# A change to a kernel

A Trainium2 kernel in Tile. Each change is traced through the code before it is run; then its result is given, and at the end why.

## The inputs

From the reference program:

~~~python
D_MODEL = 1024
BATCH = 1
SEQ = 512
DEPTH = 1
CHUNK = 64
N_HEADS_A = 4
HEAD_DIM_A = 64
WIDTH_A = N_HEADS_A * 2 * HEAD_DIM_A
Q_BLOCK = 128
N_HEADS_B = 8
HEAD_DIM_B = 64
WIDTH_B = N_HEADS_B * HEAD_DIM_B
N_PREV_CHUNKS = 8
REL_CLIP = 128
IN_COLS = 3 * WIDTH_A + 3 * WIDTH_B + 2 * D_MODEL
N_EXPERTS = 32
TOP_K = 4
D_FF = 1024
SWIGLU_ALPHA = 1.702
SWIGLU_LIMIT = 7.0
EXPERT_BLOCK = 128
DEEPNORM_ALPHA = (2 * DEPTH) ** 0.25
DEEPNORM_BETA = (8 * DEPTH) ** -0.25
LN_EPS = 1e-5
HEAD_DIM = D_MODEL // 16
NSA_HEADS = 6
NSA_KV_GROUPS = 2
NSA_HPG = NSA_HEADS // NSA_KV_GROUPS
CMP_BLOCK = 32
CMP_STRIDE = 16
CMP_HIDDEN = 2 * HEAD_DIM
SLC_BLOCK = 64
SLC_TOPN = 16
WINDOW = 512
NSA_QBLOCK = 64
FORCE_BONUS = 1000.0
NEG_BIG = -1e30
LB_FLOOR = 1e-30
SB_HEADS = 4
SB_QBLOCK = 128
HG_HEADS = 6
HG_KDIM = HEAD_DIM
HG_VDIM = HEAD_DIM
HG_CHUNK = 64
NUM_BUCKETS = 32
MAX_DISTANCE = 128
D_NSA = NSA_HEADS * HEAD_DIM
D_KV = NSA_KV_GROUPS * HEAD_DIM
D_SB = SB_HEADS * HEAD_DIM
def setup_inputs(seed=0):
    out = dict(first_inputs(seed))
    for name, value in second_inputs(seed + 1).items():
        if name != "x":
            out[name + "_2"] = value
    return out
def setup_inputs(seed=0):
    import zlib
    import numpy as np
    out = dict(_drawn_inputs(seed))
    spreads = {}
    factors = {'b_gate': 8.0,
     'lambda_q1': 24.477,
     'lambda_k1': 3.869,
     'lambda_q2': 4.906,
     'lambda_k2': 6.718,
     'subln_w': 5.452,
     'rel_bias': 8.0,
     'w_branch_b': 3.459,
     'b_router': 8.0,
     'b_exp_in': 8.0,
     'b_exp_out': 8.0,
     'cmp_pos_2': 8.0,
     'w_ck1_2': 5.547,
     'w_ck2_2': 5.529,
     'hg_norm_w_2': 5.943,
     'rel_bias_2': 5.089,
     'ln_b_2': 2.667}
    for name, (base, spread) in spreads.items():
        noise = np.random.default_rng([zlib.crc32(name.encode()), seed]).standard_normal(out[name].shape)
        drawn = base * np.exp(spread * noise) if base else spread * noise
        out[name] = jnp.asarray(drawn.astype(out[name].dtype))
    for name, factor in factors.items():
        out[name] = (out[name] * factor).astype(out[name].dtype)
    return out
~~~

## The kernel

This version passes the check below. Parts that the changes do not touch are left out, as marked.

~~~python
from contextlib import ExitStack
import numpy as np
import concourse.bacc as bacc
import concourse.bass as bass
import concourse.mybir as mybir
import concourse.tile as tile
from concourse._compat import with_exitstack
from concourse.bass_utils import run_bass_kernel_spmd
F32 = mybir.dt.float32
FR = mybir.dt.float32r
BF = mybir.dt.bfloat16
I32 = mybir.dt.int32
U32 = mybir.dt.uint32
AF = mybir.ActivationFunctionType
OP = mybir.AluOpType
AX = mybir.AxisListType
NEG = -1.0e30
ALPHA = 2.0 ** 0.25
NS, NH = 17, 10
LL = 6, 1
CE = 24
LP = 1
SM = 4
XO = "g0123"
MA, ME, MP, MV = 8, 14, 24, 34
HO, HI = 6, 3
W2 = 25
L2 = 1, 1
WC = 3
PV = (0,)
YS = ()
QT = "S"
MB = 0
SE = 12
PG = ()
FI = -1
RP = 1
HP = 50
F1, F2, F3 = "svpbqc", "h", "z"
WS, WN, WZ = 34, 78, 50
ZO = 3, 0, 1, 4, 2
FL, FS, FB = 9, 2, 0
AE = 29
RQ, LQ, S2 = 0, 0, 1
PO = (0, 1, 8, 12)
HK = (4, 5)
GE = 2
NL = "aAzZxyvw"
CH = "zZ"
P2 = 0
PB = 0
LE = 1
PS = (3,)
HF = 160
GX = 10
OL, OS, OL2, OS2, OE = 1, 1, 6, 0, 20
PK = [(k, i) for k in range(3) for i in range(4) if k < 2 or i]
GMAX = 7.0 * (1.0 + float(np.tanh(7.0 * 0.851)))
def f(ap):
    return ap.bitcast(F32)
def mix_in(main, fill, nm, nf):
    i = j = 0
    for _ in main:
        i += 1
        while j * nm < i * nf:
            j += 1
            if next(fill, 1):
                break
    for _ in fill:
        pass
def weave(*gs):
    gs = [[0.0, 1.0 / n, g] for g, n in gs]
    while gs:
        x = min(gs, key=lambda x: x[0])
        x[0] += x[1]
        if next(x[2], 1):
            gs.remove(x)
        else:
            yield
class K:
    def __init__(self, tc, ctx, a, out, dbg):
        self.tc, self.nc, self.a, self.out, self.dbg = tc, tc.nc, a, out, dbg
        E = ctx.enter_context
        self.const = E(tc.tile_pool(name="const", bufs=1))
        self.S = E(tc.tile_pool(name="S", bufs=NS))
        self.W = E(tc.tile_pool(name="W", bufs=2))
        self.P = E(tc.tile_pool(name="P", bufs=2, space=bass.MemoryType.PSUM))
        self.D = E(tc.tile_pool(name="D", bufs=1, space=bass.MemoryType.DRAM))
        self.n = self.nsc = 0
        self.ws_init()
    def uid(self, s):
        self.n += 1
        return f"{s}_{self.n}"
    def slot(self, shape, dt=FR, name="s", tag=None):
        small = tag == "H" if tag else int(np.prod(shape[1:])) <= 1024
        return self.S.tile(shape, dt, name=self.uid(name), tag="H" if small else "S", bufs=NH if small else NS)
    def ps(self, shape, tag, bufs):
        return self.P.tile(shape, F32, name=self.uid(tag), tag=tag, bufs=bufs)
    def mm(self, shape=(128, 512)):
        return self.ps(list(shape), "mm", 4)
    def tp(self, shape=(128, 4, 128)):
        return self.ps(list(shape), "tp", 2)
    def sc(self, shape=(128, 512)):
        return self.ps(list(shape), "sc", 2)
    def scm(self):
        self.nsc += 1
        return self.mm() if SM and self.nsc % SM == 0 else self.sc()
    def w(self, shape, dt, tag, bufs=2):
        return self.W.tile(shape, dt, name=self.uid(tag), tag=tag, bufs=bufs)
    def mm3(self, out, l, r, start, stop, **kw):
        (lh, ll), (rh, rl) = l, r
        mm = self.nc.tensor.matmul
        mm(out, lh, rh, start=start, stop=False, **kw)
        mm(out, lh, rl, start=False, stop=False, **kw)
        mm(out, ll, rh, start=False, stop=stop, **kw)
    def mm3s(self, ops, start, stop):
        for x, y in ((0, 0), (0, 1), (1, 0)):
            for out, l, r in ops:
                self.nc.tensor.matmul(out, l[x], r[y], start=start and x == y, stop=stop and x == 1)
    def split(self, src, hi, lo, scale=1.0, eng=None):
        nc = self.nc
        nc.scalar.activation(hi, src, AF.Copy, scale=scale)
        if scale == 1.0:
            (eng or nc.vector).tensor_tensor(lo, src, f(hi), op=OP.subtract)
        else:
            nc.vector.scalar_tensor_tensor(lo, src, scale, f(hi), op0=OP.mult, op1=OP.subtract)
    def ws_init(self):
        self.plan, self.raws, self.ready = [], [], []
        self.ws_ld = self.ws_sp = self.ws_used = 0
        self.look_l, self.look_s = 2, 1
        self.ws_cap = self.moe_at = 1 << 30
    def ws_add(self, shape, *pieces, joint=False, extra=False):
        self.plan.append((shape, pieces, joint, extra))
    def ws_cols(self, w, c0, n):
        w3 = w.rearrange("(k p) c -> p k c", p=128)[:, :, c0:c0 + n]
        self.ws_add([128, w3.shape[1], n], (lambda r: r, w3))
    def ws_pump(self, nl, ns):
# ... lines 138 to 146 left out
        while self.ws_sp < min(ns, self.ws_ld):
# ... lines 148 to 158 left out
            self.ws_sp += 1
    def ws_get(self):
        i = self.ws_used
        self.ws_used += 1
        self.ws_pump(i + 1 + self.look_s + self.look_l, i + 1 + self.look_s)
        r = self.ready[i]
        self.ready[i] = None
        return r
    def gb(self, g, b):
        t = self.slot([128, 2, 1024], F32, "gb")
        for i, n in enumerate((g, b)):
            ap = self.a[n]
            self.nc.sync.dma_start(t[:, i, :], bass.AP(tensor=ap.tensor, offset=ap.offset, ap=[[0, 128], [1, 1024]]))
        return t[:, 0, :], t[:, 1, :]
    def consts(self):
        nc, c = self.nc, self.const
        t = self.w([128, 512], I32, "s")
        nc.gpsimd.iota(t[:, :128], pattern=[[1, 128]], base=0, channel_multiplier=-1)
        self.ident = c.tile([128, 128], F32, name="ident")
        nc.vector.tensor_scalar(self.ident, t[:, :128], 0.0, None, op0=OP.is_equal)
        self.ones = c.tile([128, 128], F32, name="ones")
        nc.vector.memset(self.ones, 1.0)
        self.eps = c.tile([128, 1], F32, name="eps")
        nc.vector.memset(self.eps, 1e-5)
        self.mhalf = c.tile([128, 8], F32, name="mhalf")
        nc.vector.memset(self.mhalf, -0.5)
    def dists(self):
        nc = self.nc
        self.dist = self.slot([128, 512], F32, "dist")
        t2 = self.w([128, 512], I32, "s")
        nc.gpsimd.iota(t2, pattern=[[1, 512]], base=-384, channel_multiplier=-1)
        nc.scalar.activation(self.dist, t2, AF.Abs)
    def ln(self, x, g, b, out, kind, pool=1):
# ... lines 192 to 209 left out
        for i, sl in enumerate(sls):
            nc.scalar.activation(out[:, sl], x[:, sl], AF.Identity, scale=r[:, 1:2], bias=r[:, 2:3])
            nc.vector.tensor_tensor(out[:, sl], out[:, sl], g[:, sl], op=OP.mult)
            (nc.gpsimd if i < pool else nc.vector).tensor_tensor(out[:, sl], out[:, sl], b[:, sl], op=OP.add)
    def transp(self, src, i, hi, lo):
        nc = self.nc
        for g in range(2):
            tp = self.tp()
            for k in range(4):
                nc.tensor.transpose(tp[:, k, :], src[:, (4 * g + k) * 128:(4 * g + k + 1) * 128], self.ident)
            self.split(tp, hi[g][:, :, i * 128:(i + 1) * 128], lo[g][:, :, i * 128:(i + 1) * 128])
    def block1(self):
# ... lines 222 to 225 left out
        xT = [xs[i // 2][:, i % 2, :] for i in range(4)]
# ... lines 227 to 234 left out
        def gate_cols(n):
            jj, t, x = n // 4, n // 2 % 2, n % 2
            self.ws_cols(w_in, 3072 + t * 1024 + jj * 256 + 128 * x, 128)
# ... lines 238 to 262 left out
        hd = self.D.tile([512, 1024], F32, name="hd")
# ... lines 264 to 271 left out
        def proj_t(ps, w, c):
            for k in range(8):
                self.mm3(ps, (w[0][:, k, c:c + 128], w[1][:, k, c:c + 128]), rt(k), k == 0, k == 7)
                yield
# ... lines 276 to 297 left out
        def scores(qk, i, biases):
            kl = (i + 1) * 128
            sc = [self.sc() for _ in range(2)]
            q = slice(i * 128, i * 128 + 128)
            ps = [slice(0, 64), slice(64, 128)]
            self.mm3s([(sc[s][:, :kl], (qk[p, 0, 0, q], qk[p, 0, 1, q]), (qk[p, 1, 0, :kl], qk[p, 1, 1, :kl]))
                       for s, p in enumerate(ps)], True, True)
            return [self.softmax_exp(sc[s], kl, biases[s][:, 512 - kl:]) for s in range(2)]
# ... lines 306 to 314 left out
            def finish(i, p0):
                self.pT(p0, i, aT[:, i, :])
                yield
                self.pv(o, i, lambda kt: vt[:, kt, vc], aT[:, i, :])
# ... lines 319 to 357 left out
            def finish(i, ps):
                for s, p0 in enumerate(ps):
                    self.pT(p0, i, aTs[s][:, i, :])
                yield
                for s in range(2):
                    self.pv(o[64 * s:64 * s + 64], i, lambda kt: vt[:, kt, vc[s]], aTs[s][:, i, :])
                    yield
# ... lines 365 to 380 left out
        def gate(n):
            jj, t, x = n // 4, n // 2 % 2, n % 2
            if n % 4 == 0:
                gts[jj] = self.slot([128, 2, 2, 512], F32, "gt")
            ps = self.mm()
            yield from proj_t(ps, self.ws_get(), 0)
            j = 8 * t + 2 * jj + x
            nc.scalar.activation(gts[jj][:, t, x, :], ps, AF.Tanh, scale=0.5, bias=hbg[:, j:j + 1])
# ... lines 389 to 409 left out
        def fill(u):
            if u < 7:
                yield from unit_proj(u + 1)
            for n in range(u, GX if u == 7 else u + 1):
                yield from gate(n)
# ... lines 415 to 426 left out
        for _ in first:
# ... lines 428 to 432 left out
        sub = c.tile([128, 1], F32, name="sub")
        nc.scalar.dma_start(sub, a["subln_w"].rearrange("(p o) -> p o", o=1))
        bgate = c.tile([128, 16], F32, name="bgate")
        nc.scalar.dma_start(bgate, a["b_gate"])
        lamj = self.w([128, 512], F32, "s")[:, :64]
        lams = c.tile([128, 4], F32, name="lams")
# ... lines 439 to 442 left out
        nlam = c.tile([128, 1], F32, name="nlam")
        nc.vector.scalar_tensor_tensor(nlam, lams[:, 1:2], -0.2, lams[:, 0:1], op0=OP.add, op1=OP.subtract)
        nc.vector.tensor_scalar(sub, sub, 0.8, None, op0=OP.mult)
        hbg = c.tile([128, 16], F32, name="hbg")
        nc.vector.tensor_scalar(hbg, bgate, 0.5, None, op0=OP.mult)
        for u in range(8):
            if u == 2:
                rbd = self.D.tile([128, 8, 384], F32, name="rbd")
                nrb0 = c.tile([128, 8], F32, name="nrb0")
# ... lines 452 to 487 left out
        h1d = self.D.tile([512, 1024], F32, name="h1d")
        self.h1d = h1d
        def sink(i, h1):
            if not S2:
                yield
            tk = slice(128 * i, 128 * i + 128)
            nc.scalar.dma_start(h1d[tk, :], h1)
            if self.dbg == "h1":
                nc.sync.dma_start(self.out[tk, :], h1)
            self.route_t(i, h1)
            if S2:
                yield
            self.route(i)
        hs = [self.slot([128, 1024], F32, "hr") for _ in range(4)]
        self.out_proj(mTh, mTl, hd, hs, "ln1_g", "ln1_b", sink, "aA")
    def moe_plan(self):
        a = self.a
        self.moe_at = len(self.plan)
        def w_in(e):
            for k in range(8):
                n = 1024 if e == 0 and k in HK else 2048
                for c in range(0, 2048, n):
                    self.ws_add([128, n], (lambda r: r, a["w_exp_in"][e, k * 128:(k + 1) * 128, c:c + n]),
                                extra=n == 1024)
        def w_out(e):
            for k in range(4):
                self.ws_add([128, 2, 1024], (lambda r: r, a["w_exp_out"][e, k * 256:(k + 1) * 256, :]
                                             .rearrange("(k p) c -> p k c", p=128)))
        for e in range(31):
            w_in(e)
            if e:
                w_out(e - 1)
        w_out(30)
        w_in(31)
        w_out(31)
    def moe_consts(self):
# ... lines 524 to 526 left out
        self.br = c.tile([128, 32], F32, name="br")
        ap = a["b_router"]
        nc.scalar.dma_start(self.br, bass.AP(tensor=ap.tensor, offset=ap.offset, ap=[[0, 128], [1, 32]]))
        it = self.w([128, 512], I32, "s")
        nc.gpsimd.iota(it[:, :128], pattern=[[1, 128]], base=1, channel_multiplier=0)
        self.iota1 = c.tile([128, 128], F32, name="iota1")
        nc.vector.tensor_copy(self.iota1, it[:, :128])
        self.iota32 = c.tile([128, 32], F32, name="iota32")
        nc.vector.tensor_scalar(self.iota32, self.iota1[:, :32], -1.0, None, op0=OP.add)
        it = self.w([128, 512], I32, "s")
        nc.gpsimd.iota(it[:, :128], pattern=[[1, 128]], base=0, channel_multiplier=-1)
        self.tri = c.tile([128, 128], BF, name="tri")
        nc.vector.tensor_scalar(self.tri, it[:, :128], 0.0, None, op0=OP.is_gt)
        self.onesb = c.tile([128, 128], BF, name="onesb")
        nc.vector.memset(self.onesb, 1.0)
        self.pidx = c.tile([128, 1], F32, name="pidx")
        nc.vector.tensor_scalar(self.pidx, it[:, 0:1], -1.0, None, op0=OP.mult)
        self.pbig = c.tile([128, 1], F32, name="pbig")
        nc.vector.tensor_scalar(self.pbig, self.pidx, 4096.0, None, op0=OP.add)
        self.pidx1 = c.tile([128, 1], F32, name="pidx1")
        nc.vector.tensor_scalar(self.pidx1, self.pidx, 1.0, None, op0=OP.add)
        e64 = c.tile([64, 32], FR, name="e64")
        for i in range(2):
            sl = slice(32 * i, 32 * i + 32)
            nc.vector.tensor_copy(e64[sl, :], self.ident[sl, sl])
        self.e64 = e64
        self.selb = c.tile([128, 4, 32], BF, name="selb")
        self.posm = c.tile([128, 4, 32], F32, name="posm")
        self.V = c.tile([128, 4, 32, 6], BF, name="V")
        for i in range(4):
            nc.vector.memset(self.V[:, i, :, 1], 128.0 * i - 4096.0)
        self.gate_in, self.hx = {}, {}
        self.G = c.tile([128, 4, 32], F32, name="G")
        self.ybuf = self.D.tile([2048, 1024], F32, name="ybuf")
        self.identb = c.tile([128, 128], BF, name="identb")
        nc.vector.tensor_copy(self.identb, self.ident)
    def oh4(self, ixf):
        oh = self.w([128, 4, 32], F32, "oh4", 1)
        self.nc.vector.tensor_tensor(oh, self.iota32[:, None, :].to_broadcast([128, 4, 32]),
                                     ixf[:, :, None].to_broadcast([128, 4, 32]), op=OP.is_equal)
        return oh
    def route_t(self, i, h1):
        nc = self.nc
        hx = self.hx[i] = self.slot([128, 8, 128], F32, "hx")
        for g in range(2):
            tp = self.tp()
            for k in range(4):
                nc.tensor.transpose(tp[:, k, :], h1[:, (4 * g + k) * 128:(4 * g + k + 1) * 128], self.ident)
            nc.scalar.copy(hx[:, 4 * g:4 * g + 4, :], tp)
    def route(self, i):
        nc, hx = self.nc, self.hx.pop(i)
        ps = self.sc()
        for k in range(8):
            nc.tensor.matmul(ps[:, :32], hx[:, k, :], self.wr[:, k, :], start=k == 0, stop=k == 7)
# ... lines 581 to 584 left out
        ix = self.w([128, 8], U32, "ix")
# ... lines 586 to 588 left out
        oh = self.oh4(ixf)
# ... lines 590 to 601 left out
    def gates_of(self, i):
        nc = self.nc
        mx, ixf = self.gate_in.pop(i)
        nm = self.w([128, 1], F32, "nm")
        nc.vector.tensor_scalar(nm, mx[:, 0:1], -1.0, None, op0=OP.mult)
        g4 = self.w([128, 4], F32, "g4")
        sm = self.w([128, 1], F32, "gsm")
        nc.scalar.activation(g4, mx[:, 0:4], AF.Exp, bias=nm, accum_out=sm)
        nc.vector.reciprocal(sm, sm)
        nc.vector.tensor_scalar(g4, g4, sm, None, op0=OP.mult)
        oh = self.oh4(ixf)
        nc.vector.tensor_tensor(oh, oh, g4[:, :, None].to_broadcast([128, 4, 32]), op=OP.mult)
        nc.vector.tensor_reduce(out=self.G[:, i, :], in_=oh.rearrange("p j e -> p e j"), axis=AX.X, op=OP.add)
        self.split3(self.G[:, i, :], self.V[:, i, :, 3:6])
    def split3(self, src, dst):
        nc = self.nc
        r = self.w([128, 32], F32, "sp3")[:, :src.shape[1]]
        nc.vector.tensor_copy(dst[:, :, 0], src)
        nc.vector.tensor_tensor(r, src, dst[:, :, 0], op=OP.subtract)
        nc.vector.tensor_copy(dst[:, :, 1], r)
        nc.vector.tensor_tensor(dst[:, :, 2], r, dst[:, :, 1], op=OP.subtract)
    def moe_bias(self):
        nc, a = self.nc, self.a
        self.bin = self.slot([64, 2048], FR, "bin")
        for c in range(2):
            sl = slice(1024 * c, 1024 * c + 1024)
            raw = self.slot([64, 1024], F32, "braw")
            for i in range(2):
                nc.gpsimd.dma_start(raw[32 * i:32 * i + 32, :], a["b_exp_in"][:, sl])
            nc.scalar.activation(self.bin[:, sl], raw, AF.Copy)
            nc.vector.tensor_tensor(raw[32:64, :], raw[32:64, :], f(self.bin[32:64, sl]), op=OP.subtract)
            nc.scalar.activation(self.bin[32:64, sl], raw[32:64, :], AF.Copy)
    def moe_xg(self):
        xg = self.slot([128, 2, 1024], F32, "xg")
        self.xg = [xg[:, i, :] for i in range(2)]
        for x in self.xg:
            self.nc.gpsimd.memset(x, 0.0)
    def plane_zero(self):
        nc = self.nc
        z = self.slot([128, 1024], F32, "z0")
        nc.gpsimd.memset(z, 0.0)
        for i in range(4):
            nc.scalar.dma_start(self.ybuf[1536 + 128 * i:1664 + 128 * i, :], z)
    def acc_load(self):
        nc = self.nc
        self.acc = [self.slot([128, 2, 1024], F32, "acc") for _ in range(2)]
        bout = self.slot([32, 1024], F32, "bout")
        nc.gpsimd.dma_start(bout, self.a["b_exp_out"])
        for i in range(4):
            nc.gpsimd.dma_start(self.acc[i // 2][:, i % 2, :], self.h1d[128 * i:128 * i + 128, :])
        return bout
    def acc_bias(self, bout):
        nc = self.nc
        for i in range(4):
            tp = self.tp()
            nc.tensor.transpose(tp[:32, 0, :], self.G[:, i, :], self.ident)
            gT = self.w([32, 128], F32, "gT", 1)
            nc.scalar.copy(gT, tp[:32, 0, :])
            for n in range(2):
                pb = self.sc()
                nsl = slice(512 * n, 512 * n + 512)
                nc.tensor.matmul(pb, gT, bout[:, nsl], start=True, stop=True)
                av = self.acc[i // 2][:, i % 2, nsl]
                nc.vector.scalar_tensor_tensor(av, av, ALPHA, pb, op0=OP.mult, op1=OP.add)
    def onehot(self, e):
        oh = self.w([128, 4, 128], BF, "oh", 1)
        self.nc.vector.tensor_tensor(oh, self.iota1[:, None, :].to_broadcast([128, 4, 128]),
                                     self.posm[:, :, e:e + 1].to_broadcast([128, 4, 128]), op=OP.is_equal)
        return oh
    def moe_index(self, e, gates=True):
        oh, V = self.onehot(e), [self.V[:, i, e, :] for i in range(4)]
        return self.slots_of(oh, V), self.gates_at(oh, V) if gates else None
    def slots_of(self, oh, V):
        nc = self.nc
        ps = self.tp()
        for i in range(4):
            nc.tensor.matmul(ps[:, 0, :3], oh[:, i, :], V[i][:, 0:3], start=i == 0, stop=i == 3)
        ixf = self.w([128, 2], F32, "sxf")
        nc.vector.tensor_reduce(out=ixf[:, 1:2], in_=ps[:, 0, 0:3], axis=AX.X, op=OP.add)
        nc.vector.tensor_reduce(out=ixf[:, 0:1], in_=ps[:, 0, 0:2], axis=AX.X, op=OP.add)
        ix = self.w([128, 2], I32, "sx", 6)
        nc.vector.tensor_scalar(ix, ixf, self.pbig, None, op0=OP.add)
        return ix.bitcast(U32)
    def gates_at(self, oh, V):
        nc = self.nc
        ps = self.tp()
        for i in range(4):
            nc.tensor.matmul(ps[:, 0, :3], oh[:, i, :], V[i][:, 3:6], start=i == 0, stop=i == 3)
        g = self.w([128, 1], F32, "sg", 4)
        nc.vector.tensor_reduce(out=g, in_=ps[:, 0, 0:3], axis=AX.X, op=OP.add)
        return g
    def moe_gather(self, e, ix):
        nc = self.nc
        xg = self.xg[e % 2]
        nc.gpsimd.indirect_dma_start(out=xg, out_offset=None, in_=self.h1d[:, :],
                                     in_offset=bass.IndirectOffsetOnAxis(ap=ix[:, 0:1], axis=0),
                                     bounds_check=511, oob_is_err=False)
        return xg
    def t128(self, src, scale=1.0):
        nc = self.nc
        xT = [self.slot([128, 8, 128], FR, "xT") for _ in range(2)]
        for g in range(2):
            tp = self.tp()
            for k in range(4):
                nc.tensor.transpose(tp[:, k, :], src[g][:, k * 128:(k + 1) * 128], self.ident)
            ks = slice(4 * g, 4 * g + 4)
            self.split(tp, xT[0][:, ks, :], xT[1][:, ks, :], scale)
        return xT
    def moe_h(self, xT, ones, brow, get, hb=None):
        nc = self.nc
        hb = hb or [self.mm() for _ in range(4)]
        for n in range(4):
            nc.tensor.matmul(hb[n], ones, brow[:, n * 512:(n + 1) * 512], start=True, stop=False)
        k = n = 0
        while k < 8:
            wh, wl = get()
            for c in range(0, wh.shape[1], 512):
                self.mm3(hb[n], (xT[0][:, k, :], xT[1][:, k, :]), (wh[:, c:c + 512], wl[:, c:c + 512]), False, k == 7)
                k, n = k + n // 3, (n + 1) % 4
        return hb
    def swiglu(self, hb):
        nc = self.nc
        r = []
        for n in range(2):
            t = self.w([128, 512], F32, "s", 2)
            nc.scalar.activation(t, hb[n], AF.Tanh, scale=0.851)
            u = self.w([128, 512], F32, "p", 4)
            nc.scalar.activation(u, hb[2 + n], AF.Identity, bias=1.0)
            nc.vector.scalar_tensor_tensor(t, t, 1.0, hb[n], op0=OP.add, op1=OP.mult)
            nc.vector.tensor_scalar(u, u, 8.0, -6.0, op0=OP.min, op1=OP.max)
            nc.vector.scalar_tensor_tensor(u, t, GMAX, u, op0=OP.min, op1=OP.mult)
            r.append(u)
        return r
    def moe_y(self, aT, get, bank=None):
        yb = [(bank or self.sc)() for _ in range(2)]
        k = n = 0
        while k < 8:
            wh, wl = get()
            if len(wh.shape) == 3:
                wh, wl = (x.rearrange("p k c -> p (k c)") for x in (wh, wl))
            for c in range(0, wh.shape[1], 512):
                self.mm3(yb[n], (aT[0][:, k, :], aT[1][:, k, :]), (wh[:, c:c + 512], wl[:, c:c + 512]), k == 0, k == 7)
                k, n = k + n, 1 - n
        return yb
    def y_out(self, yb, ix, g):
        nc = self.nc
        y = self.slot([128, 1024], F32, "h4")
        for n in range(2):
            nc.scalar.activation(y[:, n * 512:n * 512 + 512], yb[n], AF.Copy, scale=g)
        self.moe_scatter(y, ix)
    def moe_scatter(self, y, ix):
        self.nc.gpsimd.indirect_dma_start(out=self.ybuf[:, :], out_offset=bass.IndirectOffsetOnAxis(ap=ix[:, 1:2], axis=0),
                                          in_=y, in_offset=None, bounds_check=2047, oob_is_err=False)
    def plane(self, k):
        r = []
        for i in range(4):
            n = 2 if k in PS else 1
            if i % n == 0:
                yp = self.slot([128, n, 1024], F32, "yp")
                r0 = k * 512 + i * 128
                (self.nc.sync if k in YS else self.nc.gpsimd).dma_start(yp, self.ybuf[r0:r0 + 128 * n, :].rearrange("(i p) c -> p i c", p=128))
            r.append(yp[:, i % n, :])
        return k, r
    def combine(self, k, yp, tiles=range(4)):
        for i in tiles:
            av = self.acc[i // 2][:, i % 2, :]
            (self.nc.gpsimd if (k, i) in PK else self.nc.vector).tensor_tensor(av, av, yp[i], op=OP.add)
    def count(self):
# ... lines 770 to 773 left out
        self.xb = xb = c.tile([128, 32], F32, name="xb")
# ... lines 775 to 777 left out
        self.nx = c.tile([128, 2], F32, name="nx")
        nc.vector.tensor_reduce(out=self.nx[:, 0:1], in_=xb, axis=AX.X, op=OP.add)
        nxi = c.tile([128, 2], I32, name="nxi")
        nc.vector.tensor_copy(nxi[:, 0:1], self.nx[:, 0:1])
        self.nxi = nxi
    def overflow(self, free):
        nc, a = self.nc, self.a
        n = nc.values_load(self.nxi[0:1, 0:1], min_val=0, max_val=16)
        with self.tc.If(n > 0):
            with self.tc.For_i(0, n, 1) as j:
                t = self.slot([128, 256], F32, "ovf")
                jf, ef, bf, ecol = (t[:, x:x + 1] for x in range(4))
                cum, le, oe = t[:, 32:64], t[:, 64:96], t[:, 96:128]
                nc.vector.tensor_copy(jf, self.iota32[:, bass.ds(j, 1)])
                nc.vector.tensor_tensor_scan(cum, self.xb, self.iota32[:, 0:1].to_broadcast([128, 32]), 0.0, op0=OP.add, op1=OP.add)
                nc.vector.tensor_scalar(le, cum, jf, None, op0=OP.is_le)
                nc.vector.tensor_reduce(out=ef, in_=le, axis=AX.X, op=OP.add)
                nc.vector.tensor_tensor(le, le, self.xb, op=OP.mult)
                nc.vector.tensor_reduce(out=bf, in_=le, axis=AX.X, op=OP.add)
                nc.vector.tensor_tensor(bf, jf, bf, op=OP.subtract)
                nc.vector.tensor_scalar(bf, bf, 1.0, 128.0, op0=OP.add, op1=OP.mult)
                ei = self.w([128, 1], I32, "ovi", 1)
                nc.vector.tensor_copy(ei, ef)
                er = nc.sync.value_load(ei[0:1, 0:1], min_val=0, max_val=31)
                nc.vector.tensor_scalar(oe, self.iota32, ef, None, op0=OP.is_equal)
                pr = t[:, 128:256].rearrange("p (i e) -> p i e", i=4)
                pos = t[:, 4:8]
                oeb = oe[:, None, :].to_broadcast([128, 4, 32])
                nc.vector.tensor_tensor(pr, self.posm, oeb, op=OP.mult)
                nc.vector.tensor_reduce(out=pos, in_=pr, axis=AX.X, op=OP.add)
                nc.vector.tensor_scalar(pos, pos, bf, None, op0=OP.subtract)
                oh = self.w([128, 4, 128], BF, "oh", 1)
                nc.vector.tensor_tensor(oh, self.iota1[:, None, :].to_broadcast([128, 4, 128]),
                                        pos[:, :, None].to_broadcast([128, 4, 128]), op=OP.is_equal)
                V = self.w([128, 4, 6], BF, "ovV", 1)
                nc.vector.tensor_copy(V, self.V[:, :, 0, :])
                nc.vector.tensor_scalar(V[:, :, 0], pos, -1.0, self.pidx1, op0=OP.mult, op1=OP.add)
                nc.vector.tensor_tensor(pr, self.V[:, :, :, 2], oeb, op=OP.mult)
                nc.vector.tensor_reduce(out=t[:, 8:12], in_=pr, axis=AX.X, op=OP.add)
                nc.vector.tensor_copy(V[:, :, 2], t[:, 8:12])
                nc.vector.tensor_tensor(pr, self.G, oeb, op=OP.mult)
                nc.vector.tensor_reduce(out=t[:, 12:16], in_=pr, axis=AX.X, op=OP.add)
                self.split3(t[:, 12:16], V[:, :, 3:6])
                ix = self.slots_of(oh, [V[:, i, :] for i in range(4)])
                g = self.gates_at(oh, [V[:, i, :] for i in range(4)])
                x = self.moe_gather(free, ix)
                xT = self.t128([x[:, :512], x[:, 512:]])
                nc.vector.tensor_scalar(ecol, self.pidx, 32.0, -32.0, op0=OP.is_ge, op1=OP.mult)
                nc.vector.tensor_tensor(ecol, ecol, self.pidx, op=OP.add)
                e64 = self.w([64, 2], FR, "ove", 1)
                nc.vector.tensor_scalar(e64[:, 0:1], ecol[:64, :], ef[:64, :], None, op0=OP.is_equal)
                w1 = a["w_exp_in"][bass.ds(er, 1)].rearrange("o (k p) c -> p (o k) c", p=128)
                w2 = a["w_exp_out"][bass.ds(er, 1)].rearrange("o (k p) c -> p (o k) c", p=128)
                it = iter([w[:, k, c:c + 512] for w in (w1, w2) for k in range(8) for c in range(0, w.shape[2], 512)])
                def get():
                    raw, hi, lo = self.w([128, 512], F32, "bias", 3), self.w([128, 512], FR, "p", 4), self.w([128, 512], FR, "p", 4)
                    nc.sync.dma_start(raw, next(it))
                    self.split(raw, hi, lo)
                    return hi, lo
                hb = self.moe_h(xT, e64[:, 0:1].to_broadcast([64, 128]), self.bin, get)
                aT = self.t128(self.swiglu(hb), 0.5)
                self.y_out(self.moe_y(aT, get), ix, g)
    def moe(self):
        nc = self.nc
        self.look_l, self.look_s = LL
        self.ws_cap = self.moe_end
# ... lines 844 to 848 left out
        self.moe_xg()
        ix, xg, xT, gs = {}, {}, {}, {}
        for e in range(2):
            with self.tc.high_priority(RQ if e == 0 else 0):
                ix[e], _ = self.moe_index(e, False)
                xg[e] = self.moe_gather(e, ix[e])
            if FB == e:
                self.tc.no_sync_barrier()
        x0 = xg.pop(0)
        xT[0] = self.t128([x0[:, :512], x0[:, 512:]])
        aT = None
        def y(e):
            self.y_out(self.moe_y(aT, self.ws_get, self.mm if e == 0 else None), ix.pop(e), gs.pop(e))
        def gates():
            for i in range(4):
                self.gates_of(i)
            for x in range(3):
                gs[x] = self.gates_at(self.onehot(x), [self.V[:, i, x, :] for i in range(4)])
        def next_x(e):
            x = xg.pop(e)
            xT[e] = self.t128([x[:, :512], x[:, 512:]])
        for e in range(32):
            if e == OE:
                self.overflow(e % 2)
            if e == 0 and GE == 0:
                gates()
            if e + 2 < 32:
                ix[e + 2], gs[e + 2] = self.moe_index(e + 2, e > 0)
                xg[e + 2] = self.moe_gather(e + 2, ix[e + 2])
            if e == CE:
                b2 = self.block2_load()
# ... lines 880 to 886 left out
            if e == 31:
                self.look_s = LE
                oh = self.onehot(31)
                tp = self.tp()
                for i in range(4):
                    nc.tensor.matmul(tp[:, i, :], oh[:, i, :], self.identb, start=True, stop=True)
                ohT = self.slot([128, 512], FR, "ohT")
                nc.scalar.copy(ohT, tp.rearrange("p i t -> p (i t)"))
                pl = [self.plane(1)]
                y(30)
                late = [self.plane(k) for k in (2, 3)[:P2]]
            hb = self.moe_h(xT.pop(e), self.e64[:, e:e + 1].to_broadcast([64, 128]), self.bin, self.ws_get,
                            [x() for x in (self.sc, self.mm) * 2] if e == 1 else None)
            if e == AE + 1:
                self.acc_bias(bout)
            for x in pl:
                self.combine(*x)
            if e == 0:
                next_x(1)
                if GE == 1:
                    gates()
            r = self.swiglu(hb)
            if e == 0 and GE == 2:
                gates()
            if 0 < e < 31:
                y(e - 1)
            aT = self.t128(r, 0.5)
            if e == 31:
                pl = late + [self.plane(k) for k in (2, 3)[P2:]]
            if 0 < e < 31:
                next_x(e + 1)
        self.ws_cap = self.moe_end + WC
        if PB & 1:
            self.combine(*pl[0])
        if PB & 2:
            self.combine(*pl[1], (0,))
        if PB & 4:
            self.combine(*pl[1], (1,))
        yb = self.moe_y(aT, self.ws_get)
        self.tc.no_sync_barrier()
        if not PB & 1:
            self.combine(*pl[0])
        yt = self.slot([128, 2, 1024], FR, "yt")
        for n in range(2):
            nsl = slice(512 * n, 512 * n + 512)
            self.split(yb[n], yt[:, 0, nsl], yt[:, 1, nsl])
        def last(i):
            if i > 1 or not PB & 2 << i:
                self.combine(*pl[1], (i,))
            for n in range(2):
                nsl = slice(512 * n, 512 * n + 512)
                ps = self.mm()
                for x in range(2):
                    nc.tensor.matmul(ps, ohT[:, 128 * i:128 * i + 128], yt[:, x, nsl], start=x == 0, stop=x == 1)
                av = self.acc[i // 2][:, i % 2, nsl]
                nc.vector.scalar_tensor_tensor(av, ps, self.G[:, i, 31:32], av, op0=OP.mult, op1=OP.add)
        self.moe_last = last
    def softmax_exp(self, sc, kl, bias):
        nc = self.nc
        s = self.w([128, 512], F32, "s", 2)
        mn = self.w([128, 1], F32, "mn", 4)
        nc.vector.tensor_tensor_reduce(s[:, :kl], sc[:, :kl], bias, op0=OP.add, op1=OP.min, scale=1.0, scalar=3e38,
                                       accum_out=mn)
        p = self.w([128, 512], F32, "p", 4)
        sm = self.w([128, 1], F32, "sm", 6)
        nc.scalar.activation(p[:, :kl], s[:, :kl], AF.Exp, scale=-1.0, bias=mn, accum_out=sm)
        return p, sm
    def pT(self, p, i, aT):
        tp = self.tp()
        for kt in range(i + 1):
            self.nc.tensor.transpose(tp[:, kt, :], p[:, kt * 128:(kt + 1) * 128], self.ident)
        kl = 128 * i + 128
        self.nc.scalar.copy(aT[:, :kl], tp.rearrange("p k t -> p (k t)")[:, :kl])
    def pv(self, o, i, v, aT, start=True, stop=True):
        for kt in range(i + 1):
            self.nc.tensor.matmul(o[:, i * 128:(i + 1) * 128], v(kt), aT[:, kt * 128:(kt + 1) * 128],
                                  start=start and kt == 0, stop=stop and kt == i)
    def block2_plan(self):
        w, a = self.a["w_in_2"], self.a
        c0 = 0
# ... lines 967 to 976 left out
    def block2_load(self):
        nc, c, a = self.nc, self.const, self.a
        cs = self.slot([128, 512], F32, "cst")
        nc.gpsimd.dma_start(cs, a["cst"][:, 0:512])
        lb = c.tile([128, 6, 3], F32, name="lb")
        nc.gpsimd.dma_start(lb[:, 0, :], a["hg_lb_2"])
        self.hnw = c.tile([128, 3], F32, name="hnw")
        nc.gpsimd.dma_start(self.hnw, a["hg_norm_w_2"])
        return cs, lb
    def block2_consts(self, cs, lb):
        nc, c, a = self.nc, self.const, self.a
        self.tmask = c.tile([128, 6, 64], mybir.dt.uint8, name="tmask")
        nc.vector.tensor_copy(self.tmask.rearrange("p a b -> p (a b)"), cs[:, :384])
        self.triI = c.tile([128, 128], F32, name="triI")
# ... lines 991 to 1001 left out
    def block2_bias(self):
# ... lines 1003 to 1008 left out
        self.t5d = self.D.tile([128, 6, 384], F32, name="t5d")
        self.t5f = c.tile([128, 6], F32, name="t5f")
# ... lines 1011 to 1023 left out
        for i, (n0, n1, c0) in enumerate(((0, 7, 159), (0, 15, 31), (7, 23, 15), (15, 31, 15))):
# ... lines 1025 to 1028 left out
    def block2(self):
        nc, a = self.nc, self.a
        TT, TS, STT, ACT = nc.vector.tensor_tensor, nc.vector.tensor_scalar, nc.vector.scalar_tensor_tensor, nc.scalar.activation
# ... lines 1032 to 1037 left out
        x2d = self.D.tile([512, 1024], F32, name="x2d")
# ... lines 1039 to 1043 left out
        T = {}
        def hv_proj(i, w):
            ps = self.mm()
            for x in range(2):
                for k in range(8):
                    self.mm3(ps[:, 256 * x:256 * x + 256], rtt(k, i), (w[x][0][:, k, :], w[x][1][:, k, :]), k == 0, k == 7)
            nc.scalar.copy(T["hv"][:, i, :], ps)
# ... lines 1051 to 1066 left out
        def proj_t(n=128):
            w = self.ws_get()
            ps = self.mm()
            for k in range(8):
                self.mm3(ps[:n], (w[0][:, k, :], w[1][:, k, :]), rt(k), k == 0, k == 7)
                yield
            self.pj = ps
        def P_fq(j):
            T["hj", j] = self.slot([128, 4, 512], F32, "hj")
            yield from proj_t()
            nc.vector.tensor_copy(T["hj", j][:, 0, :], self.pj)
            yield from proj_t()
            nc.scalar.copy(T["hj", j][:, 1, :], self.pj)
# ... lines 1080 to 1119 left out
        def P_blocks():
# ... lines 1121 to 1123 left out
            for t in range(2):
                yield from proj_t()
                Yr = self.slot([128, 16, 2, 32], F32, "Yr")
                Y = self.slot([128, 16, 2, 64], FR, "Y")
# ... lines 1128 to 1185 left out
        def P_nq():
            nq = self.slot([128, 2, 2, 512], FR, "nq")
            T["nq"] = [nq[:, 0], nq[:, 1], self.slot([128, 2, 512], FR, "nq")]
            for j in range(3):
                yield from proj_t()
                self.split(self.pj, T["nq"][j][:, 0, :], T["nq"][j][:, 1, :], scale=-0.125)
        def silu(dst):
            t = self.w([128, 512], F32, "s", 2)
            ACT(t, self.pj, AF.Tanh, scale=0.5)
            STT(dst, t, 1.0, self.pj, op0=OP.add, op1=OP.mult)
        mT = {}
        def mslot(j):
            q = j // 4
            if q not in mT:
                mT[q] = self.slot([128, 4, 512], FR, "mTh"), self.slot([128, 4, 512], FR, "mTl")
            return mT[q][0][:, j % 4, :], mT[q][1][:, j % 4, :]
        def P_zh():
            for j in range(3):
                yield from proj_t()
                z = self.slot([128, 512], F32, "z")
                silu(z)
                tp = self.tp()
                for c in range(4):
                    nc.tensor.transpose(tp[:, c, :], T["ho"][:, j, 128 * c:128 * c + 128], self.ident)
                t = self.w([128, 512], F32, "p", 4)
                STT(t, tp.rearrange("p c t -> p (c t)"), self.hnw[:, j:j + 1], z, op0=OP.mult, op1=OP.mult)
                self.split(t, *mslot(5 + j), scale=0.5)
        def P_z():
            z4, z1 = self.slot([128, 4, 512], F32, "z4"), self.slot([128, 512], F32, "z1")
            z = [z4[:, x, :] for x in range(4)] + [z1]
            for x, j in enumerate(ZO):
                yield from proj_t()
                silu(z[x])
                T["z", j] = z[x]
        def mix(j, o):
            while ("z", j) not in T:
                yield
            t = self.w([128, 512], F32, "p", 4)
            TT(t, T["z", j], o, op=OP.mult)
            self.split(t, *mslot(j), scale=0.5)
        lb = self.lb
        hps = slice(0, 64), slice(64, 128)
        def hgrn_in(j):
# ... lines 1229 to 1238 left out
            B = f_
# ... lines 1240 to 1263 left out
        def hgrn_tree(j):
            S4, B, q, key, att = T["hg", j]
            for lv in range(6):
                half = 2 << lv
                L = S4[:, 2 + lv % 2, :]
# ... lines 1269 to 1271 left out
                R = Bv[:, :, 0, half - 1:half].to_broadcast([128, 4 * nb, half])
# ... lines 1273 to 1276 left out
                Q = T["Q"][:, lv % 2]
# ... lines 1278 to 1290 left out
        def hgrn_out(j):
            S4, B, q, key, att = T.pop(("hg", j))
            QK = self.slot([128, 2, 512], F32, "hw")
# ... lines 1294 to 1300 left out
            D = self.w([128, 4], F32, "hD")
# ... lines 1302 to 1309 left out
            S = self.w([128, 128], F32, "hS", 2)
# ... lines 1311 to 1313 left out
            for c in range(4):
                cs = slice(128 * c, 128 * c + 128)
                if c < 3:
                    U = self.sc()
# ... lines 1318 to 1340 left out
        def hgrn():
            T["ho"] = self.slot([128, 3, 512], F32, "ho")
            T["Q"] = self.slot([128, 2, 2, 256], F32, "hq", QT)
            nc.gpsimd.memset(T["Q"], 0.0)
            for j in range(5):
                yield from weave(*[(g(x), n) for g, x, n in ((hgrn_out, j - 2, HO), (hgrn_tree, j - 1, 12), (hgrn_in, j, HI))
                                   if 0 <= x < 3])
        def stick():
            c0 = (0, 0, 384, 640)
            def pair():
                return self.slot([128, 2, 512], F32, "sa"), self.slot([128, 2, 768], F32, "sb")
            def at(p, kt, x=slice(None)):
                return p[kt > 0][:, x, c0[kt]:c0[kt] + 512 - 128 * kt]
            for j in range(2):
# ... lines 1355 to 1445 left out
                def finish(i, br, ps):
                    aT = self.slot([128, 2, 512], F32, "aT")
                    for s, p0 in enumerate(ps):
                        self.pT(p0, i, aT[:, s, :])
                    yield
                    for s in range(2):
                        hp = slice(64 * s, 64 * s + 64)
                        self.pv(o[hp], i, lambda kt: T["v"][:, br, kt, hp], aT[:, s, :], False, br == 1 and i == 3)
                        yield
# ... lines 1455 to 1478 left out
        def chain(*gs):
            for x in gs:
                yield from x
        for _ in P_fq(0):
            pass
        def bias():
            self.block2_bias()
            yield
        def some(g, n):
            for _ in range(n):
                if next(g, 1):
                    break
                yield
# ... lines 1492 to 1495 left out
        for _ in weave((chain(*[parts[x]() for x in F2]), W2), (some(st, SE), max(SE, 1))):
            pass
        for _ in weave((st, WS), (ns, WN), (chain(*[parts[x]() for x in F3]), WZ)):
# ... lines 1499 to 1505 left out
        def sink(i, y):
            q = 512 if i == 3 else 1024
            for c in range(0, 1024, q):
                (nc.scalar if c else nc.sync).dma_start(self.out[128 * i:128 * i + 128, c:c + q], y[:, c:c + q])
            yield
# ... lines 1511 to 1550 left out
def tile_kernel(ctx: ExitStack, tc: tile.TileContext, a, out, dbg=None):
    k = K(tc, ctx, a, out, dbg)
    k.block1()
    if dbg not in ("attn", "merged", "h1"):
        k.moe()
        k.block2()
def lay_out(i):
# ... lines 1558 to 1567 left out
    r["b_gate"] = np.ascontiguousarray(r["b_gate"][0].reshape(16, 128).T)
    def pair(c0):
        return [c0 + 64 * h + d for h in (0, 3, 1, 4, 2, 5) for d in range(64)]
    def span(c0, n):
        return list(range(c0, c0 + n))
    fq = [c for j in range(3) for c0 in (2962, 2578) for c in span(c0 + 128 * j, 128)]
# ... lines 1574 to 1601 left out
def build(arrs, out_shape=(512, 1024), dbg=None):
    nc = bacc.Bacc("TRN2", target_bir_lowering=False, num_devices=1)
    aps = {}
    for n, v in arrs.items():
        aps[n] = nc.dram_tensor(f"in_{n}_dram", v.shape, mybir.dt.from_np(v.dtype), kind="ExternalInput").ap()
    o = nc.dram_tensor("out_0_dram", out_shape, F32, kind="ExternalOutput").ap()
    with tile.TileContext(nc) as tc:
        tile_kernel(tc, aps, o, dbg)
    return nc
def kernel(**inputs):
    arrs = lay_out(inputs)
    nc = build(arrs)
    r = run_bass_kernel_spmd(nc, [{f"in_{n}_dram": v for n, v in arrs.items()}], core_ids=[0])
    return r.results[0]["out_0_dram"].reshape(1, 512, 1024)
~~~

## The check

Each version is built for the chip and then run in the instruction-level simulator with its race detector on. The run must end, and the outputs must be finite and agree with the reference within bounds. A version can fail by a data race, a semaphore race, a deadlock, NaN or inf, wrong values, a read of memory that it has not written, or a refusal by the build. The simulator fills memory that was never written with NaN and refuses most reads of bytes that still belong to an earlier tile. Tile gives a tile its slot at its first write; tiles of one tag take their slots in the order in which the code first writes them, while other ready work may be reordered; a deadlock over slots is found when the kernel is built.

## Change 1, to the kernel above

~~~diff
--- before.py
+++ after.py
@@ -112,7 +112,7 @@
         mm = self.nc.tensor.matmul
         mm(out, lh, rh, start=start, stop=False, **kw)
         mm(out, lh, rl, start=False, stop=False, **kw)
-        mm(out, ll, rh, start=False, stop=stop, **kw)
+        return mm(out, ll, rh, start=False, stop=stop, **kw)
     def mm3s(self, ops, start, stop):
         for x, y in ((0, 0), (0, 1), (1, 0)):
             for out, l, r in ops:
@@ -512,7 +512,7 @@
         def w_out(e):
             for k in range(4):
                 self.ws_add([128, 2, 1024], (lambda r: r, a["w_exp_out"][e, k * 256:(k + 1) * 256, :]
-                                             .rearrange("(k p) c -> p k c", p=128)))
+                                             .rearrange("(p k) c -> p k c", k=2)))
         for e in range(31):
             w_in(e)
             if e:
@@ -545,7 +545,8 @@
         nc.vector.tensor_scalar(self.pbig, self.pidx, 4096.0, None, op0=OP.add)
         self.pidx1 = c.tile([128, 1], F32, name="pidx1")
         nc.vector.tensor_scalar(self.pidx1, self.pidx, 1.0, None, op0=OP.add)
-        e64 = c.tile([64, 32], FR, name="e64")
+        e64 = c.tile([128, 32], FR, name="e64")
+        nc.gpsimd.memset(f(e64), 0.0)
         for i in range(2):
             sl = slice(32 * i, 32 * i + 32)
             nc.vector.tensor_copy(e64[sl, :], self.ident[sl, sl])
@@ -555,6 +556,9 @@
         self.V = c.tile([128, 4, 32, 6], BF, name="V")
         for i in range(4):
             nc.vector.memset(self.V[:, i, :, 1], 128.0 * i - 4096.0)
+        self.m6 = c.tile([128, 6], F32, name="m6")
+        nc.vector.memset(self.m6, 1.0)
+        nc.vector.memset(self.m6[:, 3:4], 0.0)
         self.gate_in, self.hx = {}, {}
         self.G = c.tile([128, 4, 32], F32, name="G")
         self.ybuf = self.D.tile([2048, 1024], F32, name="ybuf")
@@ -622,13 +626,14 @@
         nc.vector.tensor_tensor(dst[:, :, 2], r, dst[:, :, 1], op=OP.subtract)
     def moe_bias(self):
         nc, a = self.nc, self.a
-        self.bin = self.slot([64, 2048], FR, "bin")
+        self.bin = self.slot([128, 2048], FR, "bin")
+        nc.gpsimd.memset(f(self.bin[64:128, :]), 0.0)
         for c in range(2):
             sl = slice(1024 * c, 1024 * c + 1024)
             raw = self.slot([64, 1024], F32, "braw")
             for i in range(2):
                 nc.gpsimd.dma_start(raw[32 * i:32 * i + 32, :], a["b_exp_in"][:, sl])
-            nc.scalar.activation(self.bin[:, sl], raw, AF.Copy)
+            nc.scalar.activation(self.bin[:64, sl], raw, AF.Copy)
             nc.vector.tensor_tensor(raw[32:64, :], raw[32:64, :], f(self.bin[32:64, sl]), op=OP.subtract)
             nc.scalar.activation(self.bin[32:64, sl], raw[32:64, :], AF.Copy)
     def moe_xg(self):
@@ -670,7 +675,17 @@
         return oh
     def moe_index(self, e, gates=True):
         oh, V = self.onehot(e), [self.V[:, i, e, :] for i in range(4)]
-        return self.slots_of(oh, V), self.gates_at(oh, V) if gates else None
+        if not gates:
+            return self.slots_of(oh, V), None
+        nc = self.nc
+        ps = self.tp()
+        for i in range(4):
+            nc.tensor.matmul(ps[:, 0, :6], oh[:, i, :], V[i], start=i == 0, stop=i == 3)
+        sc = self.w([128, 6], F32, "sxg", 4)
+        nc.vector.tensor_tensor_scan(sc, self.m6, ps[:, 0, :6], 0.0, op0=OP.mult, op1=OP.add)
+        ix = self.w([128, 2], I32, "sx", 6)
+        nc.vector.tensor_scalar(ix, sc[:, 1:3], self.pbig, None, op0=OP.add)
+        return ix.bitcast(U32), sc[:, 5:6]
     def slots_of(self, oh, V):
         nc = self.nc
         ps = self.tp()
@@ -698,16 +713,22 @@
                                      bounds_check=511, oob_is_err=False)
         return xg
     def t128(self, src, scale=1.0):
-        nc = self.nc
         xT = [self.slot([128, 8, 128], FR, "xT") for _ in range(2)]
+        for _ in self.t128_in(xT, src, scale):
+            pass
+        return xT
+    def t128_in(self, xT, src, scale=1.0, pairs=False):
+        nc = self.nc
         for g in range(2):
             tp = self.tp()
             for k in range(4):
-                nc.tensor.transpose(tp[:, k, :], src[g][:, k * 128:(k + 1) * 128], self.ident)
+                c0 = k // 2 * 256 + k % 2
+                nc.tensor.transpose(tp[:, k, :], src[g][:, c0:c0 + 255:2] if pairs else src[g][:, k * 128:(k + 1) * 128],
+                                    self.ident)
             ks = slice(4 * g, 4 * g + 4)
             self.split(tp, xT[0][:, ks, :], xT[1][:, ks, :], scale)
-        return xT
-    def moe_h(self, xT, ones, brow, get, hb=None):
+            yield
+    def moe_h(self, xT, ones, brow, get, hb=None, beside=None):
         nc = self.nc
         hb = hb or [self.mm() for _ in range(4)]
         for n in range(4):
@@ -716,8 +737,13 @@
         while k < 8:
             wh, wl = get()
             for c in range(0, wh.shape[1], 512):
-                self.mm3(hb[n], (xT[0][:, k, :], xT[1][:, k, :]), (wh[:, c:c + 512], wl[:, c:c + 512]), False, k == 7)
+                at = self.mm3(hb[n], (xT[0][:, k, :], xT[1][:, k, :]), (wh[:, c:c + 512], wl[:, c:c + 512]), False, k == 7)
                 k, n = k + n // 3, (n + 1) % 4
+                if beside and n == 0 and k < 8:
+                    with self.tc.issue_after(at.ins):
+                        next(beside, 0)
+        for _ in beside or ():
+            pass
         return hb
     def swiglu(self, hb):
         nc = self.nc
@@ -834,7 +860,7 @@
                     nc.sync.dma_start(raw, next(it))
                     self.split(raw, hi, lo)
                     return hi, lo
-                hb = self.moe_h(xT, e64[:, 0:1].to_broadcast([64, 128]), self.bin, get)
+                hb = self.moe_h(xT, e64[:, 0:1].to_broadcast([64, 128]), self.bin[:64, :], get)
                 aT = self.t128(self.swiglu(hb), 0.5)
                 self.y_out(self.moe_y(aT, get), ix, g)
     def moe(self):
@@ -856,7 +882,7 @@
                 self.tc.no_sync_barrier()
         x0 = xg.pop(0)
         xT[0] = self.t128([x0[:, :512], x0[:, 512:]])
-        aT = None
+        aT = r = None
         def y(e):
             self.y_out(self.moe_y(aT, self.ws_get, self.mm if e == 0 else None), ix.pop(e), gs.pop(e))
         def gates():
@@ -864,9 +890,17 @@
                 self.gates_of(i)
             for x in range(3):
                 gs[x] = self.gates_at(self.onehot(x), [self.V[:, i, x, :] for i in range(4)])
-        def next_x(e):
-            x = xg.pop(e)
-            xT[e] = self.t128([x[:, :512], x[:, 512:]])
+        def beside(e):
+            nonlocal aT
+            if e == 0:
+                yield
+            elif r is not None:
+                aT = [self.slot([128, 8, 128], FR, "xT") for _ in range(2)]
+                yield from self.t128_in(aT, r, 0.5, True)
+            if e < 31:
+                x = xg.pop(e + 1)
+                xT[e + 1] = [self.slot([128, 8, 128], FR, "xT") for _ in range(2)]
+                yield from self.t128_in(xT[e + 1], [x[:, :512], x[:, 512:]])
         for e in range(32):
             if e == OE:
                 self.overflow(e % 2)
@@ -895,26 +929,26 @@
                 pl = [self.plane(1)]
                 y(30)
                 late = [self.plane(k) for k in (2, 3)[:P2]]
-            hb = self.moe_h(xT.pop(e), self.e64[:, e:e + 1].to_broadcast([64, 128]), self.bin, self.ws_get,
-                            [x() for x in (self.sc, self.mm) * 2] if e == 1 else None)
+            hb = self.moe_h(xT.pop(e), self.e64[:, e:e + 1].to_broadcast([128, 128]), self.bin, self.ws_get,
+                            [x() for x in (self.sc, self.mm) * 2] if e == 1 else None, beside(e))
             if e == AE + 1:
                 self.acc_bias(bout)
             for x in pl:
                 self.combine(*x)
-            if e == 0:
-                next_x(1)
-                if GE == 1:
-                    gates()
+            if e == 0 and GE == 1:
+                gates()
             r = self.swiglu(hb)
             if e == 0 and GE == 2:
                 gates()
             if 0 < e < 31:
                 y(e - 1)
-            aT = self.t128(r, 0.5)
+            if e in (30, 31):
+                aT = [self.slot([128, 8, 128], FR, "xT") for _ in range(2)]
+                for _ in self.t128_in(aT, r, 0.5, True):
+                    pass
+                r = None
             if e == 31:
                 pl = late + [self.plane(k) for k in (2, 3)[P2:]]
-            if 0 < e < 31:
-                next_x(e + 1)
         self.ws_cap = self.moe_end + WC
         if PB & 1:
             self.combine(*pl[0])
~~~

### Trace

1. The diff, hunk by hunk.
- `mm3`: returns its last matmul.
- `w_out`: row layout becomes `(p k)`, k=2.
- `e64`: [64,32] to [128,32] FR, plus a GpSimd memset through `f()`.
- `m6`: new const [128,6].
- `moe_bias`: `bin` becomes [128,2048] FR, tag S; memset of partitions 64:128 through `f()`.
- `moe_index`: one matmul group of 6 columns in a "tp" tile, a scan, new tag "sxg" with bufs 4.
- `t128`/`t128_in`: generator form; `pairs` reads stride-2 columns.
- `moe_h`: steps `beside` under `issue_after`.
- `overflow`: passes `self.bin[:64, :]`.
- `moe`: `beside(e)` replaces `next_x`; aT transposes move; bias matmul K=128.

2. Do the weight layout and `pairs` agree? Piece q of `w_out` now holds row 256q+2p+kk at partition p, index kk. `moe_y` flattens `(k c)` to 2048 columns; `k, n = k + n, 1 - n` gives (k,n) = (0,0),(0,1),(1,0),(1,1) for q=0, so chunk k=2q+kk. In `t128_in`, chunk 4g+k reads `r[g]` from `c0 = k // 2 * 256 + k % 2`. g=0: c0 = 0, 1, 256, 257. Slice 257:512:2 has 128 columns, last 511. Chunk 6 (g=1, k=2): feature 512+256+2p; weights q=3, kk=0: 768+2p. Chunk 7: 769+2p on both sides. They match. `overflow` keeps its own `(k p)` weights with the unpaired `t128`, so it stays consistent.

3. Bias matmul at K=128. `e64[:, e:e+1]` broadcast [128,128] against `bin` [128,512]. Rows 0:64 of `e64` are written by the two copies after the memset, and rows 64:128 are zero. `bin[64:128]` is zeroed and `bin[:64]` is written by the activations. The extra terms are 0×0 and every byte read has a writer. Bytes per partition are unchanged: `bin` 8192, still tag S since 2048 > 1024. Legality: the passing code writes FR tiles only with FR outputs and uses `f()` for reads; here float32 writes land in tiles that a matmul reads as FR. The Trainium skill does not say whether the builder objects. This remains an open risk, not a finding.

4. The scan in `moe_index`. With state = m6·state + ps and m6 = 1,1,1,0,1,1: sc0=p0, sc1=p0+p1, sc2=p0+p1+p2, sc3=p3, sc5=p3+p4+p5. `sc[:, 1:3]` equals the old `ixf` order (sum of 0:2, then of 0:3) and `sc[:, 5:6]` is the gate. The operand order fits the printed use in `overflow`, where `cum` adds `xb` and zero. Only one input is in PSUM, which the Trainium skill ("PSUM — Partial Sum Buffer") allows for VectorE. Are `V[..., 3:6]` written first? `moe_index(e + 2, e > 0)`: e=0 takes `slots_of`; `gates()` runs later at e=0 (GE=2); expert 3 at e=1 is the first reader. Closed by that order.

5. "sxg" slots. gs[3] is made at e=1 and released by y(3) at e=4. At the top of e=4, gs[6] is made: live 3,4,5,6 = 4. At e=5, gs[7] needs gs[3]'s slot, whose reader was traced at e=4. Four suffice, the same count as the old "sg". "sx" lifetimes are unchanged.

6. Which aT does y(e-1) see? `beside(e)` is lazy and is drained inside `moe_h`, before `r` is reassigned. e=0: a yield, then xT[1]. e=1: r is swiglu(0), aT is built, y(0) follows. e=30: `beside` builds aT from r(29), y(29) runs, then the explicit block builds aT from r(30), r=None. e=31: y(30) precedes `moe_h`; `beside(31)` does nothing; aT(31) is built explicitly. Every pairing is right. `beside(e)` has four yields and `moe_h` offers seven steps (n==0 after k=1..7); all four fit.

7. Gather buffers. xg[e+2] overwrites buffer e%2 at the top of e; xg[e] was transposed in `beside(e-1)`, traced earlier. `overflow(e % 2)` uses that same free buffer. Tile orders the write after those reads.

8. Moved read of r, tag "p", bufs 4. In the passing code `t128(r, 0.5)` consumed both `u` tiles within iteration e. Now they stay live until `beside(e+1)`. Ordinary trips: r(e-1) is read in `moe_h(e)`, r(e) is written after; at most 4 live, which fits. Between swiglu(19) and `beside(20)` stands `if e == OE: self.overflow(e % 2)` with OE=20. So the two `u` tiles of r(19) hold two of the four "p" slots across the whole `If` block; their readers are traced after it, and an `If` block is scheduled as a unit that outside instructions cannot enter.

9. Demand for "p" inside `overflow`, two slots free. In `moe_h`, each `get()` takes hi and lo, two tiles, consumed by `mm3` before the next pair: it runs serially in two slots. `swiglu(hb)` takes two `u`; both are read by `t128(..., 0.5)` and released before `moe_y` calls `get()`. Could the first `moe_y` pair take slots ahead of `u`? Tiles of one tag are first written in code order, so u0, u1, then hi, lo. u0 needs the last hi released by the k=7 matmuls, which depend on nothing later. The suspicion of a certain cycle on "p" closes: peak need is exactly 2, with no spare slot. The block has no prefetch room but can finish.

10. PSUM tags. "tp" tiles in `beside` are released by `split` on ScalarE and VectorE. Do those engines wait on something behind the transposes? swiglu(e) waits for hb(e), but is traced after the splits. At e=1 hb takes 2 "sc" and 2 "mm"; y(0) takes 2 "mm": total 4 of 4, as before. At e≥2 hb(e) takes all four "mm" once swiglu(e-1) and y(0)'s readers finish; neither needs `beside(e)`.

11. Tags H and S. xT tiles ([128,8,128] = 1024) and y are tag H, NH=10. During `moe_h(e)`: xT(e) 2, aT(e-1) 2, xT(e+1) 2, then y 1. Across `overflow`, before: xT[20] and aT(19) live, 4; now only xT[20], 2. Demand falls. Weight tiles: `ws_pump` is left out, so its tags and whether it draws on "p" are not visible; plan order and `ws_get` order are unchanged. Space grows by 32 B plus four small "sxg" slots.

12. `issue_after(at.ins)`. It adds edges from the transposes to a matmul traced earlier. That matmul needs xT(e), its weights and hb, all traced before the step, so the edges point forward only. `at.ins` is an attribute not used elsewhere in the printed code; the build must accept it. The stride-2 transpose input steps along the free dimension only, which "SBUF — State Buffer" in the Trainium skill describes as the meaning of later dims.

13. Weighing. No certain fault follows from the printed lines: layouts, scan, aT pairing and slot counts close. The riskiest new access is r(19) held over `overflow`, closed by `t128(self.swiglu(hb), 0.5)` releasing both `u` before `moe_y` calls `get`, with zero margin. Remaining possibilities, in order met: refusal at the float32 memsets into FR tiles or `at.ins`, then a slot deadlock around `overflow`. The forecast is a pass, with moderate confidence.

Verdict before the run: it passes the check (chance of passing: 62 in 100).

### Result

The version deadlocked.

~~~text
DeadlockException: Deadlock detected!
Tile p_2062_10104 (needed by I-10003, BassTileConditionalBlock from kernel.py::812) is waiting for a slot of tag 'p' of pool 'W' (bufs=4); only 2 of that tag's slots are held (by p_2024_9897, p_2026_9904), but this control-flow block can't start until as many are free as its body uses.
Tile whi_2241_10676 (needed by I-10678, InstActivation from kernel.py::122) is waiting for a slot of tag 'S' of pool 'S' (bufs=17); all of that tag's slots are held by bin_736_3390, raw_2032_9929, raw_2035_9947, raw_2038_9965, raw_2224_10595, raw_2230_10622, raw_2234_10647, raw_2240_10674, whi_2039_9967, whi_2225_10597, whi_2231_10624, whi_2235_10649, wlo_2040_9968, wlo_2226_10598, wlo_2232_10625, wlo_2236_10650, xg_840_4094.
If the tiles on a line above must be live at the same time, raise bufs= for their tag or give some of them another tag.
  line 1647, in kernel: nc = build(arrs)
  line 1642, in build: with tile.TileContext(nc) as tc:
~~~

## Trying a fix

The first line says that the conditional block of `overflow` needs more free slots of tag "p" (bufs=4) than the two left over by `p_2024` and `p_2026`. These are the two `u` tiles of `swiglu` at e=19. The change replaced `aT = self.t128(r, 0.5)` by a block for e 30 and 31 only, so their readers moved into `beside(20)`, traced after `self.overflow(e % 2)` at `OE` = 20. The block waits for the tiles and their readers stand behind the block. Steps 8 and 9 saw the hold, but counted peak use instead of what the block needs free at entry. The full tag "S" is likely a consequence: later weights wait for matmuls behind the block. A repair can transpose r(19) before the block; the existing explicit path does that and keeps every other overlap.

~~~diff
--- before.py
+++ after.py
@@ -943,5 +943,5 @@
             if 0 < e < 31:
                 y(e - 1)
-            if e in (30, 31):
+            if e in (OE - 1, 30, 31):
                 aT = [self.slot([128, 8, 128], FR, "xT") for _ in range(2)]
                 for _ in self.t128_in(aT, r, 0.5, True):
~~~

At e=19 both `u` tiles are read before the block, so all four "p" slots can come free. `beside(20)` finds `r` None and makes only xT[21]; `y(19)` still uses the aT just built. Tag "H" then holds xT[20] and aT(19), four tiles across the block, as in the passing kernel. Remaining risks are a fault hidden behind the scheduling, such as the float32 memsets into FR tiles, or numbers in the new scan. A pass is likely. Chance of passing: 84 in 100.

The patched version passed the check.

The run confirms that the deadlock over slots is gone and that the values agree; the patched version was not run on a chip. The patch cures the fault for the check. It gives up one overlap: the transposes of r(19) no longer run beside `moe_h(20)`, while the rest of the change stays. No hunk was tested alone, so none is proven. The cause of the full tag "S" rests on the left-out lines of `ws_pump`.

## Why change 1 failed

The deciding rule comes from the message: a control-flow block "can't start until as many are free as its body uses", so here its slots of tag "p" must be free at entry. The required count is not printed; two free slots were too few. Before the change, `aT = self.t128(r, 0.5)` read both `u` tiles within iteration 19, so no `swiglu` tile was live at `self.overflow(e % 2)`.

On a chip. The build stops while the instructions are being ordered, so no program exists and nothing reaches a chip.

The trace in hindsight. Step 8 found the pair: the tiles of r(19) "hold two of the four "p" slots across the whole `If` block". Step 9 dismissed it: "peak need is exactly 2, with no spare slot. The block has no prefetch room but can finish." It assumed without checking that a block can start once its peak need is free, although step 8 had already called the block a scheduled unit. Nothing printed supported entry with two slots held. Step 13 called r(19) held over `overflow` the riskiest new access, yet repeated the closure and forecast a pass; it listed this deadlock last, "in order met".

The risks listed before it, the memsets through `f()` and `at.ins`, are outside the repair and stand in the patched version, which passed. Step 6's "four yields" holds for e=1 to 30 of the failing version; e=0 has three and e=31 none. Step 4's "first reader" holds only for the new six-column matmul: `gates()` itself reads columns 3:6 earlier, through `gates_at`, after `gates_of` has written them.

To carry over. When a change moves a tile's last reader past a `tc.If` block, list the tags that the block's body allocates and, for each, check that the tiles still held for readers behind the block leave as many slots free as the body uses. Tiles live at entry are harmless where enough slots remain, as for tag "H" in the patched version. The block needs those slots free before it starts, so a serial count inside the body does not close the question.
